# A change to a kernel

A Trainium2 kernel in raw Bass. Each change is traced through the code before it is run; then its result is given, and at the end why.

## The inputs

From the reference program:

~~~python
D_MODEL = 1024
BATCH = 1
SEQ = 512
DEPTH = 1
CHUNK = 128
N_SGU_GROUPS = 8
SGU_WIDTH = D_MODEL
SGU_GROUP_DIM = SGU_WIDTH // N_SGU_GROUPS
N_HEADS = 8
HEAD_DIM = 128
ATTN_WIDTH = N_HEADS * HEAD_DIM
Q_BLOCK = 128
D_FF = -(-8 * D_MODEL // (3 * 256)) * 256
EPS = 1e-6
_IN_SIZES = (SGU_WIDTH, SGU_WIDTH, ATTN_WIDTH, ATTN_WIDTH, ATTN_WIDTH, D_MODEL, D_MODEL, N_HEADS)
IN_WIDTH = sum(_IN_SIZES)
IN_SPLITS = tuple(int(s) for s in np.cumsum(_IN_SIZES)[:-1])
SC_WIDTH = D_MODEL // 4
SC_GROUPS = 4
SC_KERNEL = 3
SB_HEAD_DIM = 64
SB_HEADS = (D_MODEL // 4) // SB_HEAD_DIM
SB_WIDTH = SB_HEADS * SB_HEAD_DIM
SB_BLOCK = 128
SSM_INNER = D_MODEL // 2
SSM_HEAD_DIM = 64
SSM_HEADS = SSM_INNER // SSM_HEAD_DIM
SSM_GROUPS = 2
SSM_STATE = 64
SSM_CONV = 4
SSM_CHUNK = 256
SSM_CONV_DIM = SSM_INNER + 2 * SSM_GROUPS * SSM_STATE
N_BRANCH = 3
FFN_HIDDEN = -(-8 * D_MODEL // (3 * 256)) * 256
NORM_EPS = 1e-6
N_MOD = 6
IN_PROJ = sum(PROJ_SIZES)
def setup_inputs(seed=0):
    out = dict(first_inputs(seed))
    for name, value in second_inputs(seed + 1).items():
        if name != "x":
            out[name + "_2"] = value
    return out
def setup_inputs(seed=0):
    import zlib
    import numpy as np
    out = dict(_drawn_inputs(seed))
    spreads = {}
    factors = {'g_post_mix_2': 3.342,
     'g_pre_ffn_2': 2.841,
     'g_post_ffn_2': 3.59,
     'ssm_conv_b_2': 8.0,
     'ssm_a_log_2': 4.113,
     'ssm_d_2': 7.059,
     'ssm_norm_w_2': 8.0}
    for name, (base, spread) in spreads.items():
        noise = np.random.default_rng([zlib.crc32(name.encode()), seed]).standard_normal(out[name].shape)
        drawn = base * np.exp(spread * noise) if base else spread * noise
        out[name] = __import__('jax').numpy.asarray(drawn.astype(out[name].dtype))
    for name, factor in factors.items():
        out[name] = (out[name] * factor).astype(out[name].dtype)
    return out
~~~

## The kernel

This version passes the check below. Parts that the changes do not touch are left out, as marked.

~~~python
from contextlib import ExitStack
import numpy as np
import concourse.bass as bass
from concourse import mybir
F32 = mybir.dt.float32
F32R = mybir.dt.float32r
ALU = mybir.AluOpType
ACT = mybir.ActivationFunctionType
AX_X = mybir.AxisListType.X
P = 128
TOK = 512
NT = TOK // P
D = 1024
KD = D // P
FF = 2816
KF = FF // P
HEADS = 8
# ... lines 18 to 20 left out
U_COL, VS_COL, Q_COL, K_COL, VA_COL, GA_COL, GB_COL, F_COL = (D * n for n in range(8))
SC_COL, SBQ_COL, SBV_COL, Z_COL, XBC_COL, DT_COL, GATE_COL = 0, 768, 1280, 1536, 2048, 2816, 2824
SB_HEADS = 4
SSM_HD = 64
# ... lines 25 to 27 left out
STREAM = [
    ("q", "F", 4), ("k", "F", 4), ("va", "T", 4), ("gates", "F", 8), ("vs", "T", 4), ("u", "F", 4),
    ("out", "T", 4), ("up", "F", 22), ("down", "D", 12),
    ("sbqk", "F", 2), ("sbv", "V", 1), ("xbc", "F", 3), ("z", "F", 2), ("sc", "F", 3),
    ("merge", "B", 16), ("out2", "T", 4), ("up2", "F", 22), ("down2", "D", 12),
]
def lay_out_stream():
    units, first = [], {}
    raw = [-16, 0]
    full = mid = half = 0
    for stage, kind, count in STREAM:
        first[stage] = len(units)
        for n in range(count):
            u = {"n": len(units), "slot": len(units) % 2, "round": half // 2, "half": half % 2, "kt": 4}
# ... lines 42 to 46 left out
            if kind == "D":
# ... lines 48 to 51 left out
            half += banks // 2
# ... lines 53 to 57 left out
UNITS, FIRST = lay_out_stream()
# ... lines 59 to 73 left out
def build(nc, a, out):
    with ExitStack() as ctx:
# ... lines 76 to 78 left out
        def sem(name):
            return ctx.enter_context(nc.semaphore(name))
# ... lines 81 to 85 left out
        y_down = at("y_down", 48, [P, NT, D])
        x_res = at("x_res", 80, [P, KD, TOK])
        v_att = at("v_att", 80, [P, NT, D])
        v_lo = at("v_lo", 80, [P, NT, D], F32R)
        mrg_hi = at("mrg_hi", 80, [P, KD, TOK], F32R)
        A = 96
        x_in = at("x_in", A + 32, [P, NT, D])
        xn_1 = at("xn_1", A + 0, [P, NT, D])
        xn_2 = at("xn_2", A + 16, [P, NT, D])
# ... lines 95 to 99 left out
        v_sgu = at("v_sgu", A + 16, [P, NT, D])
# ... lines 101 to 111 left out
        y_out = at("y_out", A + 0, [P, NT, D])
# ... lines 113 to 132 left out
        att = at("att", A + 64, [P, 2, TOK])
# ... lines 134 to 158 left out
        M = 184
        ident_r = at("ident", M, [P, P], F32R)
        ident = ident_r[:].bitcast(F32)
# ... lines 162 to 168 left out
        gain_row = at("gain_row", M + 4.5, [P, D])
# ... lines 170 to 174 left out
        to_end = at("to_end", M + 12.5, [HEADS, TOK - P])
        from_start = at("from_start", M + 14.5, [HEADS, TOK - P])
# ... lines 177 to 212 left out
        quad_sel = small("quad_sel", 4)
        power = small("power", 1)
        w_col, whole_col, whole = (at(name, places[0] + kb, [P, n]) for name, kb, n in (
            ("w_col", 0, (NT - 1) * HEADS), ("whole_col", 3 / 32, 8), ("whole", 4 / 32, 8)))
# ... lines 217 to 231 left out
        bank = ctx.enter_context(nc.psum_tensor("bank", [P, 8, 512], F32))
        def sems(*names):
            return [sem(n) for n in names]
        raw_in = sems("raw_in0", "raw_in1")
        raw_first, hi_first, lo_first = sems("raw_first", "hi_first", "lo_first")
        hi_done, lo_done = sems("hi_done", "lo_done")
        acc_full, mid_used = sems("acc_full", "mid_used")
        emptied = sems(*(f"emptied{b}" for b in range(4)))
        dve_chain, act_chain, pool_chain = sems("dve_chain", "act_chain", "pool_chain")
        consts, small_in, small_2_in, gain_1_in = sems("consts", "small_in", "small_2_in", "gain_1_in")
        x_again, wf_split = sems("x_again", "wf_split")
        x_loaded = sems(*(f"x_loaded{t}" for t in range(NT)))
        y_squared, x_squared, y_root, x_root, ln_root = sems("y_squared", "x_squared", "y_root", "x_root", "ln_root")
        xn_a_ready, xn_b_ready, tr_ready = sems("xn_a_ready", "xn_b_ready", "tr_ready")
        h_hi_done, h_lo_done, stats_done, var_ready = sems("h_hi_done", "h_lo_done", "stats_done", "var_ready")
        gain_in, x_added, stored, sq_shifted = sems("gain_in", "x_added", "stored", "sq_shifted")
# ... lines 248 to 253 stand in the diff
        score_ready, score_added, max_ready, prob_ready, prob_scaled = sems(
            "score_ready", "score_added", "max_ready", "prob_ready", "prob_scaled")
        c_spread, c_kept = sems("c_spread", "c_kept")
        pt_ready, pt_hi_done, pt_lo_done, pv_done, head_out, gated_b = sems(
            "pt_ready", "pt_hi_done", "pt_lo_done", "pv_done", "head_out", "gated_b")
        v_hi_done, v_lo_done, b_sp_in = sems("v_hi_done", "v_lo_done", "b_sp_in")
        wsp_tr, wsp_done, v_normed, sgu_ready = sems("wsp_tr", "wsp_done", "v_normed", "sgu_ready")
        merged, merged_hi, merged_lo = sems("merged", "merged_hi", "merged_lo")
        act_hi_done, act_lo_done = sems("act_hi_done", "act_lo_done")
        pads_zero, conv_even, conv_odd, silu_x, z_silu = sems("pads_zero", "conv_even", "conv_odd", "silu_x", "z_silu")
        qk_hi_done = sem("qk_hi_done")
        z2_ready, ln_done, sp_ready, e_ready, att_ready, att_lo_done, v2_hi_done, av_done = sems(
            "z2_ready", "ln_done", "sp_ready", "e_ready", "att_ready", "att_lo_done", "v2_hi_done", "av_done")
        sp_full, sp_hi_done = sems("sp_full", "sp_hi_done")
        sb_summed, sb_hi_done, sb_lo_done = sems("sb_summed", "sb_hi_done", "sb_lo_done")
        short_done, sc_hi_done, sc_lo_done = sems("short_done", "sc_hi_done", "sc_lo_done")
        xs_turned, xs_done, xs_hi_done, xs_lo_done, cb_ready, cb_done = sems(
            "xs_turned", "xs_done", "xs_hi_done", "xs_lo_done", "cb_ready", "cb_done")
        xw_done, xw_hi_done, xw_lo_done, b_zero, b_turned, b_hi_done, b_lo_done = sems(
            "xw_done", "xw_hi_done", "xw_lo_done", "b_zero", "b_turned", "b_hi_done", "b_lo_done")
        c_sel_done = sem("c_sel_done")
        row_apart, row_exp, row_w_ready, c_row_ready, c_ready2, c_hi_done, c_lo_done = sems(
            "row_apart", "row_exp", "row_w_ready", "c_row_ready", "c_ready2", "c_hi_done", "c_lo_done")
        states_in, state_ready, state_hi_done, state_lo_done = sems("states_in", "state_ready", "state_hi_done", "state_lo_done")
        dec_ready, dec_done, g_ready, g_hi_done, g_lo_done, ys_done, y_head = sems(
            "dec_ready", "dec_done", "g_ready", "g_hi_done", "g_lo_done", "ys_done", "y_head")
        y_gated, sq_done, ss_ready, ms2_ready, rr_ready = sems("y_gated", "sq_done", "ss_ready", "ms2_ready", "rr_ready")
        rr_diags, rr_spread = sems("rr_diags", "rr_spread")
        y_normed, ssm_hi_done, ssm_lo_done = sems("y_normed", "ssm_hi_done", "ssm_lo_done")
        m2_ready, m2_hi_done, m2_lo_done = sems("m2_ready", "m2_hi_done", "m2_lo_done")
        def wait(eng, s, value):
            if not isinstance(value, int) or value > 0:
                eng.wait_ge(s, value)
# ... lines 287 to 297 left out
        def wait_emptied(eng, n, b, pace=STILL):
            u = UNITS[n]
            wait(eng, emptied[2 * u["half"] + b], u["round"] + 1 + pace.by(pace.rounds))
        def ktiles(t, k, width):
            return t[:, :].rearrange("p (k c) -> p k c", c=width)[:, 0:k, :]
        class Chain:
            def __init__(self, eng, s):
                self.eng, self.sem, self.count, self.turn, self.each = eng, s, 0, None, 0
            def then(self, ins):
                self.count += 1
                ins.then_inc(self.sem, 1)
                self.wait()
            def wait(self):
                v = self.count if self.turn is None else self.count + self.turn * self.each
                self.eng.wait_ge(self.sem, v)
# ... lines 313 to 319 left out
        n_qk2, n_v2, n_x, n_z, n_sc = (FIRST[s] for s in ("sbqk", "sbv", "xbc", "z", "sc"))
# ... lines 321 to 323 left out
        ATT_TASKS = [(h, i) for h in range(HEADS) for i in range(NT)]
        SB_TASKS = [(h, j) for h in range(SB_HEADS) for j in reversed(range(NT))]
        SSD_HEADS = [0, 4, 1, 5, 2, 6, 3, 7]
        SSD_PAIRS = [0, 2, 1, 3]
        PAIR_DONE = [3, 4, 7, 8]
        CHUNKS = [slice(P * j, P * j + P) for j in range(NT)]
# ... lines 330 to 337 stand in the diff
        DVE_LAST = "m0 x0 m1 x1 m2 x2 m3 x3"
        ACT_LAST = "q0 e0 q1 e1 q2 e2 q3 e3"
        def steps(order):
            return [(step[0], int(step[1])) for step in order.split()]
        HALVES = [slice(0, 512), slice(512, 1024)]
        def strips(ap):
            return ap.rearrange("p (s n) -> p s n", n=256)
        def x_part(t, half):
            k = 4 * (t % 2) + 2 * half
            return x_res[:, k:k + 2, 256 * (t // 2):256 * (t // 2) + 256]
        def y_part(k, t, half):
            if k == 1:
                return y_strips[:, 2 * t:2 * t + 2, 256:512] if half == 0 else strips(y_second[:, t, :])
            return strips((y_down if k == 3 else y_out)[:, t, HALVES[half]])
        def token_half(g):
            return slice(256 * g, 256 * g + 256)
        def turned_b(cols):
            return bank[:, 4, 0:TOK - P].rearrange("p (c n) -> p c n", n=P)[:, :, cols]
# ... lines 356 to 361 left out
        def att_cols(task):
            o = 384 * (task % 2)
            return slice(o, o + WIDTH[SB_TASKS[task][1]])
        def pt_blocks(t, i):
            return t[:, P * i:P * i + PT_STEP * (i + 1)].rearrange("p (j n) -> p j n", n=PT_STEP)[:, :, 0:P]
        def pt_row(t, j):
            return t[:, PT_STEP * j + P * j:PT_STEP * j + TOK]
        UPPER, LOWER = slice(0, SSM_HD), slice(SSM_HD, P)
        def sb_rows(h):
# ... lines 371 to 376 stand in the diff
        wf_raw, wf2_raw = ktiles(wf, KD, 8), ktiles(wf2, KD, 8)
        block = ctx.enter_context(nc.Block())
        @block.sync
        def _(sp):
            def kview(name):
                return a[name][0].rearrange("(k p) n -> p k n", p=P)
            w_in, w_in2 = kview("w_in"), kview("w_in_2")
            def free(n, pace=STILL):
                wait(sp, lo_done, n - 1 + pace.by(pace.units))
            def load(n, dst, src):
                sp.dma_start(dst, src).then_inc(raw_in[UNITS[n]["slot"]], 16)
# ... lines 388 to 398 left out
            def stream_f(n0, w, col0, turns):
                with sp.Fori(0, turns) as i:
                    for j in range(2):
                        load_f(n0 + j, w, 512 * i + (col0 + 256 * j), pair_pace(i))
            def stream_t(n0, w, col0):
                with sp.Fori(0, 2) as c:
                    for j in range(2):
                        load_t(n0 + j, w, 4 * j, 512 * c + col0, chunk_pace(c))
            def stream_up(n0, wg, wu, up_col):
                with sp.Fori(0, KF // 2) as i:
# ... lines 409 to 413 left out
            def stream_down(n0, w):
                with sp.Fori(0, 2) as c:
# ... lines 416 to 419 left out
            def load_small():
# ... lines 421 to 431 left out
                with nc.allow_non_contiguous_dma(reason="a few thousand scalars, once"):
                    for dst, src in loads:
                        sp.dma_start(dst, src).then_inc(small_in, 16)
            def load_small_2():
# ... lines 436 to 444 left out
                for half in range(2):
                    loads.append((d_col[64 * half:64 * half + 64, :],
                                  a["ssm_d_2"][0].rearrange("(t h) -> h t", h=2)[half].partition_broadcast(64)))
                assert len(loads) == SMALL_2
                with nc.allow_non_contiguous_dma(reason="a few thousand scalars, once"):
                    for dst, src in loads:
                        sp.dma_start(dst, src).then_inc(small_2_in, 16)
            def next_gain(name, k):
                wait_emptied(sp, POST_UNIT[k - 1], 3)
                sp.dma_start(gain_row[:], a[name][0].partition_broadcast(P)).then_inc(gain_in, 16)
# ... lines 455 to 461 stand in the diff
                        sp.dma_start(gain_1[:], column("mix_pre_g")).then_inc(gain_1_in, 16)
            load(n_q, r[:, 4:8, :], w_in[:, 4:8, Q_COL:Q_COL + 256])
            load_f(n_q + 1, w_in, Q_COL + 256)
            load_f(n_q + 2, w_in, Q_COL + 512)
            load_small()
# ... lines 467 to 472 left out
            sp.wait_ge(head_out, HEADS)
            sp.dma_start(b_sp[:], a["b_spatial"][0].partition_broadcast(P)).then_inc(b_sp_in, 16)
            stream_f(n_u, w_in, U_COL, 2)
            stream_t(n_out, kview("w_out"), 0)
            sp.wait_ge(merged, KD)
            sp.dma_start(x_in[:], x_v).then_inc(x_again, 16)
# ... lines 479 to 489 left out
            for j in range(3):
                load_f(n_sc + j, w_in2, SC_COL + 256 * j)
            w_sc2, w_sb2, w_ssm2 = kview("w_sc_out_2"), kview("w_sb_out_2"), kview("w_ssm_out_2")
            for p in range(4):
                n = n_mg + 4 * p + 3
                for g in range(3):
                    load_f(n - 3 + g, w_in2, 256 * p + (GATE_COL + D * g))
# ... lines 497 to 507 left out
            for t in range(NT):
                for half, cols in enumerate(HALVES):
                    sp.wait_ge(x_added, 8 * 3 + 2 * t + half + 1)
                    sp.dma_start(strips(out_v[t][:, cols]), x_part(t, half)).then_inc(stored, 16)
            sp.wait_ge(stored, 32 * NT)
        @block.gpsimd
        def _(gp):
# ... lines 515 to 537 left out
            then(gp.tensor_tensor(head_sel[:], ident[:, 0:HEADS], ident[:, 32:32 + HEADS], ALU.add))
            gp.tensor_tensor(start_sel[:], ident[:, 64:64 + HEADS], ident[:, 96:96 + HEADS], ALU.add)
            gp.tensor_tensor(quad_sel[0:HEADS, :], ident[0:HEADS, 0:4], ident[0:HEADS, 4:8], ALU.add)
            eye = ident[0:HEADS, 0:HEADS].rearrange("p (g q) -> p g q", q=4)
# ... lines 542 to 631 left out
        def _(act):
            then = Chain(act, act_chain).then
            def split(n, pace=STILL, part=None):
                if n >= len(UNITS):
                    return
                u = UNITS[n]
                s, size = u["slot"], 512 * u["kt"]
                wait(act, raw_in[s], u["raw"] + pace.by(pace.raw[s]))
                wait_used(act, n - 2, pace)
                cols = slice(0, size) if part is None else slice(size // 2 * part, size // 2 * (part + 1))
                ins = act.copy(w_hi[s][:, cols], raw[s][:, cols])
                if part != 0:
                    ins.then_inc(hi_done, 1)
            def square(dst, src, where):
                return act.activation(dst, src, ACT.Square, scale=float(D) ** -0.5, accum_out=where)
            def first_half(n, c, j):
                wait(act, raw_in[UNITS[n]["slot"]], UNITS[n]["raw"])
                wait_used(act, n - 2)
# ... lines 650 to 656 stand in the diff
                if shift is None:
                    ins = act.activation(dst, src, ACT.Copy, scale=scale)
                elif k % 2 == 0:
                    ins = act.activation(dst, src, ACT.Identity, bias=shift[:, k:k + 1], scale=scale)
                else:
# ... lines 662 to 665 left out
            def post_norm(k, n0, units, xn, gain, shift):
# ... lines 667 to 678 left out
                for what, t in steps(ACT_LAST if k == 3 else ACT_STEPS):
# ... lines 680 to 686 left out
                    elif what == "s":
                        for half in range(2):
                            act.wait_ge(x_added, 8 * k + 2 * t + half + 1)
                            square(y_part(k, t, half), x_part(t, half),
                                   sq_x[:, NT * half + t:NT * half + t + 1]).then_inc(x_squared, 1)
                    elif what == "n":
# ... lines 693 to 695 left out
                        act.activation(strips(xn[:, t, 0:512]), x_part(t, 0), ACT.Copy,
                                       scale=inv_rms[:, t:t + 1]).then_inc(xn_a_ready, 1)
                    elif what in "ab":
# ... lines 699 to 701 left out
                        else:
                            split(n, part=1)
# ... lines 704 to 707 left out
            def take(n, b, dst, pace=STILL, func=ACT.Copy, scale=1.0):
                wait_full(act, n, b, pace)
                act.activation(dst, bank[:, 2 * UNITS[n]["half"] + b, :], func, scale=scale).then_inc(
                    emptied[2 * UNITS[n]["half"] + b], 1)
# ... lines 712 to 731 left out
                        tile(n0 + 2 + j, act_hi[:, bass.ds(2 * i + (j + 2), 1), :].rearrange("p a n -> p (a n)"), j, pace)
            def softplus_tail():
                rb = row_b[0:HEADS, :]
                then(act.activation(rb, row_a[0:HEADS, :], ACT.Abs))
                then(act.activation(rb, rb, ACT.Exp, scale=-1.0))
# ... lines 737 to 744 stand in the diff
                    act.copy(w_hi[0][:, 0:1024], raw[0][:, 0:1024]).then_inc(hi_first, 1)
                elif what == "b" and t == 0:
                    first_half(n_q + 1, 0, 1)
                elif what in "ab":
                    split(n_q + (what == "b"), part=1)
# ... lines 750 to 753 left out
            for j in range(4):
# ... lines 755 to 757 left out
                if j == 1:
# ... lines 759 to 763 left out
                    then(act.activation(a_neg[0:HEADS, :], a_log[0:HEADS, :], ACT.Exp))
# ... lines 765 to 792 left out
            for s, (h, i) in enumerate(ATT_TASKS):
                n, w = n_g + h, P * (i + 1)
                act.wait_ge(max_ready, s + 1)
                act.activation(prob[:, s % 2, 0:w], prob[:, s % 2, 0:w], ACT.Exp, bias=neg_max[:, s % 2:s % 2 + 1],
# ... lines 797 to 804 left out
                if i < 2:
                    split(n + 1, part=i)
# ... lines 807 to 825 left out
            for j in range(2):
                if j > 0:
                    split(n_qk2 + j + 1)
                for f in range(2):
                    o = bank[:, 2 * UNITS[n_qk2 + j]["half"] + f, :]
# ... lines 831 to 847 left out
            for s in range(len(SB_TASKS) + 1):
                last_quarters = SB_QUARTERS[s - 1] if s > 0 else []
                if s < len(SB_TASKS):
# ... lines 851 to 855 left out
                    then(act.activation(t[:, 0:w], t[:, 0:w], ACT.Exp, scale=-1.0))
# ... lines 857 to 859 left out
                if s == 6:
                    act.wait_ge(row_apart, 1)
                    act.activation(to_end[:], to_end[:], ACT.Exp)
                    act.activation(from_start[:], from_start[:], ACT.Exp).then_inc(row_exp, 1)
                for q in last_quarters:
                    if q % 4 == 3:
                        split(n_x + q // 4 + 2, part=0)
                if s < len(SB_TASKS):
                    act.wait_ge(sp_full, s + 1)
                    wait(act, e_ready, NT * h)
                    act.copy(sp_hi[:, START[j]:START[j] + w], t[:, 0:w]).then_inc(sp_hi_done, 1)
                if s > 0:
# ... lines 872 to 878 stand in the diff
                    act.wait_ge(row_lin, 2)
                    softplus_tail()
                if s in SB_SUMS:
                    sb_hi_part(SB_SUMS.index(s))
                for q in last_quarters:
                    m = q // 4
                    if q % 4 == 1:
                        take(n_x + m, 0, xbc_raw[:, 2 * m, PAD:PAD + TOK] if m < 3 else z_t[:, 2 * m - 6, :])
                    if q % 4 == 3:
                        split(n_x + m + 2, part=1)
# ... lines 889 to 896 left out
            take(n_sc, 0, sc_raw[:, 0, PAD:PAD + TOK])
            act.preload_act_table(ACT.Exp)
            def decays(i):
                act.wait_ge(dec_ready, i + 1)
                wait(act, ys_done, i - 2)
                for j, cols in enumerate(CHUNKS):
                    o = HEADS * j + SSD_HEADS[i]
                    ins = act.activation(decay[i % 3][:, cols], bank[:, dec_bank(i), cols], ACT.Exp, bias=nacs_col[:, o:o + 1])
# ... lines 905 to 921 left out
            for g in range(2):
                cols = slice(SSM_HD * g, SSM_HD * g + SSM_HD)
                ins = act.copy(bt_hi[:, :, g, cols], turned_b(cols))
# ... lines 925 to 928 left out
            split(n_sc + 2)
# ... lines 930 to 937 left out
            for i in range(1, len(SSD_HEADS) + 1):
# ... lines 939 to 943 left out
                if i == 2:
                    take(n_sc + 1, 0, sc_raw[:, 2, PAD:PAD + TOK])
                if i in (3, 4):
                    split(n_mg, part=i - 3)
            take(n_sc + 2, 0, sc_raw[:, 4, PAD:PAD + TOK])
# ... lines 949 to 982 left out
        def _(dve):
            chain = Chain(dve, dve_chain)
            then = chain.then
            def split(n, pace=STILL, part=None):
                if n >= len(UNITS):
                    return
                u = UNITS[n]
                s, size = u["slot"], 512 * u["kt"]
                wait(dve, hi_done, n + 1 + pace.by(pace.units))
                cols = slice(0, size) if part is None else slice(size // 2 * part, size // 2 * (part + 1))
                ins = dve.tensor_tensor(w_lo[s][:, cols], raw[s][:, cols], w_hi[s][:, cols].bitcast(F32), ALU.subtract)
                if part != 0:
                    ins.then_inc(lo_done, 1)
            def take(n, b, dst, pace=STILL):
                wait_full(dve, n, b, pace)
                dve.tensor_copy(dst, bank[:, 2 * UNITS[n]["half"] + b, :]).then_inc(emptied[2 * UNITS[n]["half"] + b], 1)
# ... lines 999 to 1025 left out
            def post_norm(k, n0, units, old, xn, gain, shift):
                def gain_bank(c, t):
                    dve.wait_ge(y_squared, 8 * k + NT * c + t + 1)
                    dve.tensor_tensor(y_part(k, t, c), strips(bank[:, t, :]), strips(gain_row[:, HALVES[c]]),
# ... lines 1030 to 1045 left out
                for what, t in steps(DVE_LAST if k == 3 else DVE_STEPS):
                    if what == "m":
                        gain_bank(1, t)
                    elif what == "x":
# ... lines 1050 to 1058 left out
                        for half in range(2):
                            was = strips(old[:, t, HALVES[half]]) if k == 0 else x_part(t, half)
                            dve.scalar_tensor_tensor(x_part(t, half), y_part(k, t, half), inv_rms[:, t:t + 1], was,
                                                     ALU.mult, ALU.add).then_inc(x_added, 1)
                    elif what == "n":
# ... lines 1064 to 1066 left out
                        dve.tensor_scalar(strips(xn[:, t, 512:]), x_part(t, 1), inv_rms[:, t:t + 1], None,
                                          ALU.mult).then_inc(xn_b_ready, 1)
                    elif what in "ab":
# ... lines 1070 to 1072 left out
                        else:
                            split(n, part=1)
# ... lines 1075 to 1078 left out
            def value_stats(c):
                for t in range(NT):
                    wait_emptied(dve, n_vs + 1, t, chunk_pace(c))
                    ins = dve.bn_stats(bn6[:, 6 * c + 12 * t:6 * c + 12 * t + 6], v_sgu[:, t, HALVES[c]])
                ins.then_inc(stats_done, 1)
            def hidden(n0, which):
                def tile(n, m_hi, m_lo, j, pace):
# ... lines 1086 to 1088 left out
                    up = 2 * UNITS[n]["half"] + 1
# ... lines 1090 to 1118 left out
            for what, t in steps(DVE_HEAD):
                if what == "n":
                    dve.wait_ge(x_root, t + 1)
                    for cols, ready in zip(HALVES, (xn_a_ready, xn_b_ready)):
                        dve.tensor_scalar(xn_1[:, t, cols], x_in[:, t, cols], inv_rms[:, t:t + 1], None, ALU.mult).then_inc(ready, 1)
                elif what in "ab" and t == 0:
                    first_half(n_q + (what == "b"), 0, int(what == "b"))
                elif what in "ab":
                    split(n_q + (what == "b"), part=1)
# ... lines 1128 to 1131 left out
            for j in range(4):
                if j > 0:
                    split(n_q + j + 1)
                b = 2 * UNITS[n_q + j]["half"] + 1
# ... lines 1136 to 1145 left out
            ra, rb = row_a[0:HEADS, :], row_b[0:HEADS, :]
            dve.wait_ge(row_mm, 1)
            then(dve.tensor_scalar(ra, bank[0:HEADS, 4, :], bias_f[0:HEADS, :], None, ALU.add))
            dve.tensor_tensor(ra, ra, bank[32:32 + HEADS, 4, :], ALU.add).then_inc(row_lin, 1)
            split(n_va + 1)
            dve.wait_ge(row_ln, 1)
            then(dve.scalar_tensor_tensor(ra, ra, 0.0, rb, ALU.min, ALU.subtract))
            then(dve.tensor_tensor_scan(rb, ra, ra, 0.0, ALU.add, ALU.bypass))
            then(dve.tensor_scalar(ra, rb, -1.0, None, ALU.mult))
            split_rows(ra, c_rows)
# ... lines 1156 to 1160 left out
            for s in range(len(ATT_TASKS) + 3):
# ... lines 1162 to 1182 left out
                if s < len(ATT_TASKS) and i in (1, 2):
                    split(n_g + h + 1, part=i - 1)
# ... lines 1185 to 1225 left out
            post_norm(0, n_out, 2, x_in, xn_2, gain_2, None)
# ... lines 1227 to 1232 left out
            for j in range(2):
                if j > 0:
                    split(n_qk2 + j + 1)
                for f in range(2):
                    b = 2 * UNITS[n_qk2 + j]["half"] + f
# ... lines 1238 to 1248 left out
            for t in range(NT):
                heads = slice(SB_HEADS * t, SB_HEADS * t + SB_HEADS)
# ... lines 1251 to 1274 left out
            for s in range(len(SB_TASKS) + 2):
                if s < len(SB_TASKS):
# ... lines 1277 to 1279 left out
                    sp, j_cols = sp_tmp[:, s % 2, 0:w], slice(lo, lo + w)
                    dve.scalar_tensor_tensor(sp, z[:, 0:w], 0.0, sp, ALU.max, ALU.add).then_inc(sp_full, 1)
                if 3 <= s < 15:
                    convolve(2 * ((s - 3) // CONV_K), CONV_K - 1 - (s - 3) % CONV_K)
                if s < len(SB_TASKS):
                    dve.wait_ge(sp_hi_done, s + 1)
                    dve.tensor_tensor(sp_lo[:, j_cols], sp, sp_hi[:, j_cols].bitcast(F32), ALU.subtract).then_inc(sp_ready, 1)
                if 1 <= s <= len(SB_TASKS):
                    dve.wait_ge(att_ready, s)
                    dve.tensor_tensor(att_lo[:, att_cols(s - 1)], att[:, (s - 1) % 2, 0:WIDTH[SB_TASKS[s - 1][1]]],
# ... lines 1290 to 1296 left out
                if s == 1:
                    dve.wait_ge(row_mm, 2)
                    then(dve.tensor_scalar(ra, bank[0:HEADS, 7, :], bias_dt[0:HEADS, :], None, ALU.add))
                    dve.tensor_tensor(ra, ra, bank[32:32 + HEADS, 7, :], ALU.add).then_inc(row_lin, 1)
                if s == 3:
                    dve.wait_ge(row_ln, 2)
                    then(dve.scalar_tensor_tensor(ra, ra, 0.0, rb, ALU.max, ALU.add))
                    then(dve.tensor_scalar(rb, ra, a_neg[0:HEADS, :], -1.0, ALU.mult, ALU.mult))
                    dve.tensor_tensor_scan(rb, rb, rb, 0.0, ALU.add, ALU.bypass).then_inc(row_ready, 1)
                if s == 4:
                    dve.wait_ge(row_ready, 1)
                    for j2 in range(NT - 1):
                        end = rb[:, P * j2 + P - 1:P * j2 + P]
# ... lines 1310 to 1322 stand in the diff
                for q in SB_QUARTERS[s - 1] if 0 < s <= len(SB_TASKS) else []:
                    m = q // 4
# ... lines 1325 to 1330 stand in the diff
            dve.tensor_copy(dt_col[:], bank[:, 5, 0:NT * HEADS])
            dve.tensor_copy(w_col[:], bank[:, 5, 2 * NT * HEADS:(3 * NT - 1) * HEADS])
            dve.tensor_copy(whole_col[:], bank[:, 5, 3 * NT * HEADS:3 * NT * HEADS + 8])
            dve.tensor_scalar(nacs_col[:], bank[:, 5, NT * HEADS:2 * NT * HEADS], -1.0, None, ALU.mult).then_inc(cols_ready, 1)
            dve.wait_ge(av_done, len(SB_TASKS))
            dve.memset(sc_raw[:, 2:4, 0:PAD], 0.0).then_inc(pads_zero, 1)
            def split_start_rows():
                rows = from_start[:]
# ... lines 1339 to 1362 left out
            for g in range(2):
                cols = slice(SSM_HD * g, SSM_HD * g + SSM_HD)
                ins = dve.tensor_tensor(bt_lo[:, :, g, cols], turned_b(cols), bt_hi[:, :, g, cols].bitcast(F32), ALU.subtract)
            ins.then_inc(b_lo_done, 1)
            take(n_sc, 1, sc_raw[:, 1, PAD:PAD + TOK])
# ... lines 1368 to 1387 left out
            def finish_head(i):
                h = SSD_HEADS[i]
                c, rows = h // 2, slice(SSM_HD * (h % 2), SSM_HD * (h % 2) + SSM_HD)
# ... lines 1391 to 1402 left out
            split(n_sc + 2, part=0)
# ... lines 1404 to 1407 left out
            state_lo_part(0, bank[:, 6, 0:256])
            for c in (1, 2):
                was = bank[:, 6, 0:256] if c == 1 else states[1][:]
                added = bank[:, 6, 256:512] if c == 1 else bank[:, 7, 0:256]
                then(dve.tensor_tensor(by_quad(states[c][:]), by_quad(was),
# ... lines 1413 to 1421 stand in the diff
                if i > 2:
                    finish_head(i - 3)
                g_lo_part(i - 1)
                if i < len(SSD_HEADS):
                    if i % 2 == 0:
                        c_lo_part(i // 2)
                    scores(i)
                if i == 2:
                    take(n_sc + 1, 1, sc_raw[:, 3, PAD:PAD + TOK])
                if i == 4:
                    c_selector(3)
                if i in (5, 7):
                    split(n_mg, part=(i - 5) // 2)
# ... lines 1435 to 1439 left out
            take(n_sc + 2, 1, sc_raw[:, 5, PAD:PAD + TOK])
            split(n_mg + 1)
            wait_emptied(dve, n_sc + 1, 0)
            wait_emptied(dve, n_sc + 1, 1)
            wait_emptied(dve, n_sc + 2, 0)
            wait_emptied(dve, n_sc + 2, 1)
            wait_emptied(dve, n_sc, 0)
            wait_emptied(dve, n_sc, 1)
# ... lines 1448 to 1461 left out
            for q in range(2 * NT):
                ins = dve.tensor_scalar(rr_diag[:, q, :], ident[:], rr_ssm[:, q:q + 1], None, ALU.mult)
# ... lines 1464 to 1504 left out
        def _(pe):
# ... lines 1506 to 1509 left out
            def feature_part(n, f, k):
                u = UNITS[n]
                hi, lo = ktiles(w_hi[u["slot"]], 8, 256), ktiles(w_lo[u["slot"]], 8, 256)
                fs = slice(P * f, P * f + P)
                ins = three_passes(bank[:, 2 * u["half"] + f, :], hi[:, k, fs], lo[:, k, fs], h_hi[:, k, :], h_lo[:, k, :],
# ... lines 1515 to 1517 left out
            def feature_tile(n, f, pace=STILL, ks=range(KD)):
                u = UNITS[n]
                if ks[0] == 0:
                    wait(pe, lo_done, n + 1 + pace.by(pace.units))
                    wait(pe, emptied[2 * u["half"] + f], u["round"] + pace.by(pace.rounds))
# ... lines 1523 to 1526 left out
            def half_part(n, f, k, g):
                u, ts = UNITS[n], token_half(g)
                hi, lo = ktiles(w_hi[u["slot"]], 8, 256), ktiles(w_lo[u["slot"]], 8, 256)
                fs = slice(P * f, P * f + P)
                return three_passes(bank[:, 2 * u["half"] + f, ts], hi[:, k, fs], lo[:, k, fs], h_hi[:, k, ts], h_lo[:, k, ts],
                                    k == 0, k == KD - 1)
            def first_pair(c, xn, n0):
                for n in (n0, n0 + 1):
                    pe.wait_ge(lo_first, 2 * c + (n - n0) + 1)
                    for f in range(2):
                        wait(pe, emptied[2 * UNITS[n]["half"] + f], UNITS[n]["round"])
                    for part in range(2):
                        if part == 1:
                            wait(pe, lo_done, n + 1)
                        for f in range(2):
                            for k in range(4 * part, 4 * part + 4):
                                pe.wait_ge(h_lo_done, 2 * KD * c + k + 1)
                                half_part(n, f, k, 0)
                        if part == 0 and n > n0:
                            turn_half(c, xn, 1)
                for n in (n0, n0 + 1):
                    for part in range(2):
                        for f in range(2):
                            for k in range(4 * part, 4 * part + 4):
                                pe.wait_ge(h_lo_done, 2 * KD * c + KD + k + 1)
                                ins = half_part(n, f, k, 1)
                            if part == 1:
# ... lines 1554 to 1559 left out
            def token_unit(n, x_hi, x_lo, k0, first, last, pace, width=512, tiles=range(NT)):
# ... lines 1561 to 1564 left out
                for t in tiles:
                    ts = slice(P * t, P * t + P)
# ... lines 1567 to 1575 left out
            def out_chunks(n0, x_hi, x_lo, there, c, xn, gate=None):
# ... lines 1577 to 1582 left out
                last_pair(n0 + 2, x_hi, x_lo, c, xn)
# ... lines 1584 to 1594 left out
                    token_unit(n0 + j, act_hi, act_lo, u["k0"], j % 6 == 0, j == 5, STILL)
                    if j == 8:
                        pe.wait_ge(mod_out, 3)
                        mod_columns(3)
                last_pair(n0 + 10, act_hi, act_lo, 2, xn_1)
            def turn_half(c, xn, g):
# ... lines 1601 to 1607 stand in the diff
                        ins = pe.transpose(bank[:, 4 + k % 4, o:o + P], xn[:, t, P * k:P * k + P], ident[:])
                        if t % 2 == 1:
                            ins.then_inc(tr_ready, 1)
            def last_pair(n0, x_hi, x_lo, c, xn):
                first = UNITS[n0 - 1]["used"][0] == "full"
                for g in range(2):
                    for n in (n0, n0 + 1):
                        u = UNITS[n]
                        k0 = u["k0"] if "k0" in u else 4 * (n - n0)
                        hi, lo = ktiles(w_hi[u["slot"]], 4, 512), ktiles(w_lo[u["slot"]], 4, 512)
                        wait(pe, lo_done, n + 1)
                        for t in (2 * g, 2 * g + 1):
# ... lines 1620 to 1628 stand in the diff
                                ins.then_inc(acc_full, 1)
                        if n == n0 and g == 1:
                            ins.then_inc(mid_used, 1)
            def narrow(b):
                both = ktiles(wf_both, KD, 40)
                for k in range(KD):
# ... lines 1635 to 1642 left out
                ins.then_inc(mod_read, 1)
            def mod_gate(pair, b):
                pe.wait_ge(mod_summed, 2 * pair + 2)
                for w in range(2):
                    ins = pe.matmul(bank[:, b + w, :], ones[:], mod_acc[:, w, :], start=True, stop=True)
                ins.then_inc(mod_read, 1)
# ... lines 1649 to 1654 stand in the diff
            f_pairs(n_k, 2)
            pe.wait_ge(wf_split, 2)
            pe.wait_ge(consts, 2)
            narrow(4)
            for c in range(2):
                for j in range(2):
# ... lines 1661 to 1670 left out
            for s in range(len(ATT_TASKS) + 2):
# ... lines 1672 to 1682 left out
                if 1 <= s <= len(ATT_TASKS):
# ... lines 1684 to 1686 left out
                    for j in range(i + 1):
                        ins = pe.transpose(bank[:, 6, P * j:P * j + P], prob[:, b, P * j:P * j + P], ident[:])
                    ins.then_inc(pt_ready, 1)
                if s >= 2 and ATT_TASKS[s - 2][1] == NT - 1:
# ... lines 1691 to 1694 left out
                    for j in range(NT):
                        o, vs = bank[:, 7, P * j:TOK], slice(P * h, P * h + P)
# ... lines 1697 to 1701 left out
            for g in range(HEADS):
                ins = pe.transpose(bank[:, 4 + g // 4, P * (g % 4):P * (g % 4) + P], w_sp[:, g, :], ident[:])
# ... lines 1704 to 1736 left out
            for t in range(NT):
                wait_emptied(pe, n_v2, t)
            def eighth(r):
                feature_tile(n_x + r // 8, (r // 4) % 2, ks=range(2 * (r % 4), 2 * (r % 4) + 2))
            for s in range(len(SB_TASKS) + 2):
# ... lines 1742 to 1748 stand in the diff
                              skip_group_check=True).then_inc(z2_ready, 1)
                    eighth(5 * s // 2)
                if 1 <= s <= len(SB_TASKS):
                    (h, j), o = SB_TASKS[s - 1], bank[:, 4 + (s - 1) % 2, :]
                    w = WIDTH[j]
                    pe.wait_ge(sp_ready, s)
                    for j2 in range(j + 1, NT):
                        for sp in (sp_hi, sp_lo):
                            pe.matmul(o[:, P * (j2 - j):w], neg_ones[:], sp[:, START[j2]:START[j2] + WIDTH[j2]],
                                      start=False, stop=False, skip_group_check=True)
                    for sp in (sp_hi, sp_lo):
                        ins = pe.matmul(o[:, 0:w], neg_suffix[:], sp[:, START[j]:START[j] + w], start=False, stop=sp is sp_lo,
# ... lines 1761 to 1764 left out
                if s >= 2:
                    h, j = SB_TASKS[s - 2]
                    if s == len(SB_TASKS) + 1:
                        feature_tile(n_sc, 0)
# ... lines 1769 to 1773 left out
                    for part in (att_hi, att_lo):
                        ins = pe.matmul(bank[:, 6 + h % 2, P * j:TOK], v2[:, SB_HEADS * j + h, :], part[:, att_cols(s - 2)],
                                        start=(j == NT - 1 and part is att_hi), stop=(j == 0 and part is att_lo),
# ... lines 1777 to 1782 left out
            for r, row in ((0, row_a), (1, row_b)):
                for j in range(NT):
                    o = HEADS * (NT * r + j)
                    pe.transpose(bank[:, 5, o:o + HEADS], row[0:HEADS, P * j:P * j + P], ident[0:HEADS, 0:HEADS])
            pe.wait_ge(row_w_ready, 2)
            for j in range(NT - 1):
                o = HEADS * (2 * NT + j)
                pe.transpose(bank[:, 5, o:o + HEADS], to_end[:, CHUNKS[j]], ident[0:HEADS, 0:HEADS])
            o = 3 * NT * HEADS
            for g in range(2):
                ins = pe.matmul(bank[SSM_HD * g:SSM_HD * g + SSM_HD, 5, o:o + 8], group_sel[0:HEADS, g:g + 1].to_broadcast([HEADS, SSM_HD]),
                                whole[0:HEADS, :], start=True, stop=True)
            ins.then_inc(rows_turned, 1)
            feature_tile(n_sc, 1)
# ... lines 1797 to 1799 left out
            for j in range(NT):
                for c in range(4):
                    ins = pe.transpose(bank[:, 4 + j, P * c:P * c + P], xs_t[:, c, P * j:P * j + P], ident[:])
                ins.then_inc(xs_turned, 1)
            left = [(n_sc + 1 + r // 16, (r // 8) % 2, r % 8) for r in range(32)]
# ... lines 1805 to 1825 left out
            def head_products(i):
                h, q, g = SSD_HEADS[i], i // 2, i % 2
                xc = slice(SSM_HD * h, SSM_HD * h + SSM_HD)
                st_rows, sc = slice(SSM_HD * g, SSM_HD * g + SSM_HD), slice(SSM_HD * q, SSM_HD * q + SSM_HD)
# ... lines 1830 to 1832 left out
                for j, cols in enumerate(CHUNKS):
                    o = bank[0:SSM_HD, 6 + g, cols]
                    hi, lo = g_hi[:, i % 2, cols], g_lo[i % 3][:, cols]
# ... lines 1836 to 1838 left out
                for j, cols in enumerate(CHUNKS[1:]):
                    o = bank[0:SSM_HD, 6 + g, cols]
# ... lines 1841 to 1847 left out
            for j in range(NT - 1):
                ins = pe.transpose(bank[:, 4, CHUNKS[j]], xs_t[:, 4, CHUNKS[j]], ident[:])
            ins.then_inc(b_turned, 1)
            for g in range(2):
                rows = slice(SSM_HD * g, SSM_HD * g + SSM_HD)
                pe.wait_ge(xw_done, g + 2)
                for cols in CHUNKS:
                    ins = pe.matmul(bank[:, 5 + g, cols], xs_t[rows, 4, cols], xs_t[rows, 5, cols], start=True, stop=True)
# ... lines 1856 to 1864 left out
            for c in range(NT - 1):
                pe.wait_ge(xw_lo_done, c + 1)
                for g in range(2):
                    xc = slice(256 * g, 256 * g + 256)
# ... lines 1869 to 1887 left out
            def branches(n, pace):
# ... lines 1889 to 1891 left out
                for f in range(2):
                    fs = slice(P * f, P * f + P)
# ... lines 1894 to 1947 left out
~~~

## The check

Each version is built for the chip and then run in the instruction-level simulator with its race detector on. The run must end, and the outputs must be finite and agree with the reference within bounds. A version can fail by a data race, a semaphore race, a deadlock, NaN or inf, wrong values, a read of memory that it has not written, or a refusal by the build. The simulator fills memory that was never written with NaN and refuses most reads of bytes that still belong to an earlier tile.

## Change 1, to the kernel above

~~~diff
--- before.py
+++ after.py
@@ -248,6 +248,7 @@
         c_ready, mod_zero, mod_b_in, mod_summed = sems("c_ready", "mod_zero", "mod_b_in", "mod_summed")
         mod_w_in = sems("mod_w_in0", "mod_w_in1")
         mod_read, mod_out = sems("mod_read", "mod_out")
+        z2_read = sem("z2_read")
         row_mm, row_lin, row_ln, row_ready, rows_turned, cols_ready = sems(
             "row_mm", "row_lin", "row_ln", "row_ready", "rows_turned", "cols_ready")
         rows_split = sem("rows_split")
@@ -330,8 +331,8 @@
         SB_SUMS = (9, 13, 15)
         SB_QUARTERS = [range(5 * s // 4, 5 * (s + 1) // 4) for s in range(len(SB_TASKS))]
         MOD_PAIRS = [(0, 1), (2, 3), (6, 7), (8, 9), (4, 5), (10, 11)]
-        DVE_STEPS = "m0 m1 x0 x1 n0 n1 a0 a1 h0 h1 h2 m2 h3 h4 h5 m3 h6 h7 x2 b0 x3 b1 n2 n3 g0 g1 g2 g3 g4 g5 g6 g7"
-        ACT_STEPS = "q0 q1 s0 s1 n0 n1 a0 a1 h0 h1 h2 q2 h3 h4 h5 q3 h6 h7 b0 b1 s2 s3 n2 n3 g0 g1 g2 g3 g4 g5 g6 g7"
+        DVE_STEPS = "m0 m1 x0 x1 n0 n1 a0 a1 h0 h1 h2 m2 h3 h4 h5 m3 h6 h7 x2 b0 x3 n2 n3 b1 g0 g1 g2 g3 g4 g5 g6 g7"
+        ACT_STEPS = "q0 q1 s0 s1 n0 a0 n1 a1 h0 h1 h2 q2 h3 h4 h5 q3 h6 h7 b0 b1 s2 s3 n2 n3 g0 g1 g2 g3 g4 g5 g6 g7"
         POOL_STEPS = "p0 p1 r0 r1 p2 p3 r2 r3"
         DVE_HEAD = "n0 n1 a0 h0 h1 h2 h3 a1 h4 h5 h6 h7 b0 n2 n3 b1 g0 g1 g2 g3 g4 g5 g6 g7"
         ACT_HEAD = "s0 s1 a0 h0 h1 h2 h3 a1 h4 h5 h6 h7 b0 s2 s3 b1 g0 g1 g2 g3 g4 g5 g6 g7"
@@ -371,6 +372,7 @@
             return slice(SSM_HD * (h % 2), SSM_HD * (h % 2) + SSM_HD)
         def turned(k, g):
             return bank[:, 4 + k % 4, 256 * (k // 4):256 * (k // 4) + 256]
+        WARM = 32
         POST_UNIT = [n_out + 3, n_dn + 11, n_out2 + 3, n_dn2 + 11]
         SMALL, SMALL_2 = 9, 14
         wf_hi, wf_lo = ktiles(wf_both, KD, 40)[:, :, 0:8], ktiles(wf_both, KD, 40)[:, :, 32:40]
@@ -455,7 +457,8 @@
             x_v = a["x"][0].rearrange("(t p) n -> p t n", p=P)
             r = ktiles(raw[0], 8, 256)
             for t in range(NT):
-                sp.dma_start(x_in[:, t, :], x_v[:, t, :]).then_inc(x_loaded[t], 16)
+                for cols in HALVES if t < 2 else [slice(0, D)]:
+                    sp.dma_start(x_in[:, t, cols], x_v[:, t, cols]).then_inc(x_loaded[t], 16)
                 if t == 1:
                     sp.dma_start(r[:, 0:4, :], w_in[:, 0:4, Q_COL:Q_COL + 256]).then_inc(raw_first, 16)
                     with nc.allow_non_contiguous_dma(reason="a few hundred scalars, once"):
@@ -650,7 +653,7 @@
                 s = UNITS[n]["slot"]
                 act.copy(w_hi[s][:, 0:1024], raw[s][:, 0:1024]).then_inc(hi_first, 1)
             def hi_part(c, gain, shift, k, g):
-                act.wait_ge(tr_ready, 2 * KD * c + KD * g + k % 4 + 5)
+                act.wait_ge(tr_ready, 2 * KD * c + KD * g + 2 * (k % 4) + 2)
                 if k > 3:
                     act.wait_ge(h_lo_done, 2 * KD * c + KD * g + k - 3)
                 scale, src, dst = gain[:, k:k + 1], turned(k, g), h_hi[:, k, token_half(g)]
@@ -737,8 +740,9 @@
                 act.activation(rb, rb, ACT.Ln, bias=1.0).then_inc(row_ln, 1)
             for what, t in steps(ACT_HEAD):
                 if what == "s":
-                    act.wait_ge(x_loaded[t], 16)
                     for half, cols in enumerate(HALVES):
+                        if half == 0 or t < 2:
+                            act.wait_ge(x_loaded[t], 16 * (half + 1))
                         square(xn_1[:, t, cols], x_in[:, t, cols], sq_x[:, NT * half + t:NT * half + t + 1]).then_inc(x_squared, 1)
                 elif what == "a" and t == 0:
                     act.wait_ge(raw_first, 16)
@@ -872,7 +876,8 @@
                     w = WIDTH[SB_TASKS[s - 1][1]]
                     act.wait_ge(e_ready, s)
                     wait(act, att_lo_done, s - 2)
-                    then(act.activation(att[:, (s - 1) % 2, 0:w], bank[:, 4 + (s - 1) % 2, 0:w], ACT.Exp))
+                    act.activation(att[:, (s - 1) % 2, 0:w], bank[:, 4 + (s - 1) % 2, 0:w], ACT.Exp).then_inc(z2_read, 1)
+                    act.wait_ge(z2_read, s)
                     wait(act, av_done, s - 2)
                     act.copy(att_hi[:, att_cols(s - 1)], att[:, (s - 1) % 2, 0:w]).then_inc(att_ready, 1)
                 if s == 2:
@@ -1310,13 +1315,6 @@
                         dve.tensor_scalar(to_end[:, CHUNKS[j2]], rb[:, CHUNKS[j2]], -1.0, end, ALU.mult, ALU.add)
                         ins = dve.tensor_scalar(from_start[:, CHUNKS[j2]], rb[:, CHUNKS[j2 + 1]], end, None, ALU.subtract)
                     ins.then_inc(row_apart, 1)
-                if s == 8:
-                    dve.wait_ge(row_exp, 1)
-                    dve.tensor_tensor(to_end[:], to_end[:], ra[:, 0:TOK - P], ALU.mult).then_inc(row_w_ready, 1)
-                    for c in range(2):
-                        end = from_start[:, P * c + P - 1:P * c + P]
-                        ins = dve.tensor_scalar(whole[0:HEADS, 4 * c:4 * c + 4], quad_sel[0:HEADS, :], end, None, ALU.mult)
-                    ins.then_inc(row_w_ready, 1)
                 for q in SB_QUARTERS[s - 2] if s > 1 else []:
                     if q % 4 == 3:
                         split(n_x + q // 4 + 2, part=1)
@@ -1325,6 +1323,13 @@
                     if q % 4 == 3:
                         take(n_x + m, 1, xbc_raw[:, 2 * m + 1, PAD:PAD + TOK] if m < 3 else z_t[:, 2 * m - 5, :])
                         split(n_x + m + 2, part=0)
+                if s == 8:
+                    dve.wait_ge(row_exp, 1)
+                    dve.tensor_tensor(to_end[:], to_end[:], ra[:, 0:TOK - P], ALU.mult).then_inc(row_w_ready, 1)
+                    for c in range(2):
+                        end = from_start[:, P * c + P - 1:P * c + P]
+                        ins = dve.tensor_scalar(whole[0:HEADS, 4 * c:4 * c + 4], quad_sel[0:HEADS, :], end, None, ALU.mult)
+                    ins.then_inc(row_w_ready, 1)
             sum_head(SB_HEADS - 1)
             sb_lo_part(SB_HEADS - 1)
             dve.wait_ge(rows_turned, 1)
@@ -1413,9 +1418,9 @@
                                        whole_col[:, 4 * c - 4:4 * c].unsqueeze(2).broadcast_to([P, 4, SSM_HD]), ALU.mult))
                 dve.tensor_tensor(states[c][:], states[c][:], added, ALU.add).then_inc(state_ready, 1)
                 dve.wait_ge(state_ready, c)
+            split(n_sc + 2, part=1)
             for c in (1, 2):
                 state_lo_part(c, states[c][:])
-            split(n_sc + 2, part=1)
             for i in range(1, len(SSD_HEADS) + 1):
                 if i % 2 == 0 and i < len(SSD_HEADS):
                     c_product(i // 2)
@@ -1601,7 +1606,7 @@
                 if g == 1:
                     pe.wait_ge(h_lo_done, 2 * KD * c + KD)
                 for t in (2 * g, 2 * g + 1):
-                    for k in range(KD):
+                    for k in (0, 4, 1, 5, 2, 6, 3, 7):
                         if k % 4 == 0:
                             pe.wait_ge((xn_a_ready, xn_b_ready)[k // 4], NT * c + t + 1)
                         o = 256 * (k // 4) + P * (t % 2)
@@ -1620,9 +1625,9 @@
                             ts = slice(P * t, P * t + P)
                             if n == n0 and first:
                                 wait(pe, emptied[t], u["round"])
-                            if n > n0 and t == NT - 1:
-                                turn_half(c, xn, 0)
                             for k in range(4):
+                                if n > n0 and t == NT - 2 and k == 3:
+                                    turn_half(c, xn, 0)
                                 ins = three_passes(bank[:, t, :], x_hi[:, k0 + k, ts], x_lo[:, k0 + k, ts], hi[:, k, :], lo[:, k, :],
                                                    first and n == n0 and k == 0, n > n0 and k == 3)
                             if n > n0:
@@ -1649,6 +1654,8 @@
             def head_row(h):
                 return head_sel[:, h:h + 1].to_broadcast([P, P])
             pe.wait_ge(consts, 1)
+            for n in range(WARM):
+                pe.transpose(bank[:, 4, 0:P], ident[:], ident[:])
             turn_half(0, xn_1, 0)
             first_pair(0, xn_1, n_q)
             f_pairs(n_q + 2, 1)
@@ -1742,7 +1749,7 @@
                 if s < len(SB_TASKS):
                     h, j = SB_TASKS[s]
                     w = WIDTH[j]
-                    wait(pe, att_ready, s - 1)
+                    wait(pe, z2_read, s - 1)
                     pe.matmul(bank[:, 4 + s % 2, 0:w], k_st_hi[h][:, P * j:P * j + P], q_st[h][:, P * j:TOK], start=True, stop=False)
                     pe.matmul(bank[:, 4 + s % 2, 0:w], k_st_lo[h][:, P * j:P * j + P], q_st[h][:, P * j:TOK], start=False, stop=True)
                     pe.matmul(bank[:, 4 + s % 2, 0:P], ident_r[:], mask_strict[:], start=False, stop=True,
~~~

### Trace

1. The diff, in order:
 - New semaphore `z2_read`.
 - `DVE_STEPS`: `b1` moves behind `n2 n3`. `ACT_STEPS`: `a0` moves between `n0` and `n1`.
 - `WARM = 32`.
 - Sync: `x_in` for t = 0 and 1 is loaded as two 512-column DMAs, both on `x_loaded[t]`.
 - ACT `hi_part`: the `tr_ready` threshold changes from `k % 4 + 5` to `2 * (k % 4) + 2`.
 - ACT head, step `s`: waits `x_loaded[t]` at 16, then at 32 for t < 2.
 - ACT attention: the exponential out of banks 4 and 5 signals `z2_read` instead of `act_chain`.
 - DVE: the `s == 8` block moves behind the takes and splits of that step.
 - DVE: `split(n_sc + 2, part=1)` moves ahead of two `state_lo_part` calls.
 - PE `turn_half`: k order becomes 0,4,1,5,2,6,3,7.
 - PE `last_pair`: the turn moves into t = 2, ahead of k = 3.
 - PE: 32 warm-up transposes into bank 4.
 - PE scores: wait on `z2_read` instead of `att_ready`.

2. `DVE_STEPS`. Can `n2` wait for something behind `b1`? `n2` needs the root of x, which needs ACT `s2`. ACT runs its own `b0 b1` earlier, and its split waits on `raw_in` and `wait_used`, not on DVE's `b1`. In `first_pair` the PE calls `turn_half(c, xn, 1)` after part 0 of the second unit and only then waits `lo_done` at n + 1. `n2 n3` before `b1` therefore follows the PE's own order, and no cycle appears.

3. `ACT_STEPS`. `a0` now stands before `n1`, and `n1` feeds the turn in the last pair. `a0` handles the next stage's first unit, whose n - 2 is the first unit of the last pair. Its `mid_used` comes at `n == n0 and g == 1`, before the PE enters the second unit's g = 1 tiles and the moved turn. Its raw data was already needed before `q2` and `q3` in the old order, so the load cannot stand behind a gain load that waits for bank 3. This closes.

4. Input loads. The new line is `for cols in HALVES if t < 2 else [slice(0, D)]:` with `sp.dma_start(x_in[:, t, cols], x_v[:, t, cols]).then_inc(x_loaded[t], 16)`. For t = 0 the sync queue issues columns 0:512 and then 512:1024 with no wait between, both adding 16 to `x_loaded[0]`. The same holds for t = 1, and only after its pair does the `raw_first` load follow. For t = 2 and 3 there is one DMA.

5. The reader. ACT at t = 0, half = 0 runs `act.wait_ge(x_loaded[t], 16 * (half + 1))`, that is ≥ 16, and then squares `x_in[:, 0, 0:512]`. At half = 1 it waits ≥ 32. Question: does 16 mean that the first half has landed? The Trainium skill's page "DMA: Bandwidth & Descriptors" says that a DMA's engines each post their own +1 and finish independently. It also says that two DMAs in flight on one semaphore let a wait for the first pass on the second's early completions. With 128 partitions k is 16. Suppose 15 engines finished DMA 0 and one of them also finished its share of DMA 1: the value is 16 while eight partitions of columns 0:512 are still missing. The same page says that two DMAs on one queue are not ordered in their completion.

6. Does another line close this? The wait of 16 is ACT's first use of `x_loaded[0]`, and nothing on ACT earlier observes DMA 0. `step s` at t = 1 repeats the pattern on `x_loaded[1]`. The waits at 32 are total counts and sound. DVE `n0` reads `x_in` only after `x_root`, which follows both halves. The wait at 16 can thus be met by different increments, and the read of the first half is unordered with its writer. The other printed groups with several DMAs on one semaphore, such as `stored`, are waited for at the full total, here `32 * NT`; `x_loaded` itself had one DMA per semaphore before. This fault is open.

7. `turn_half` and `hi_part`. At odd t each transpose adds 1. In the new order k = 0 and 4 give 1 and 2, k = 1 and 5 give 3 and 4, and k = 3 and 7 give 7 and 8. Bank 4 + k % 4 holds both k and k + 4, complete at 2 * (k % 4) + 2. For k = 2 that is 6, and for k = 7 it is 8. The `k % 4 == 0` test still waits for `xn_a_ready` at k = 0 and `xn_b_ready` at k = 4, ahead of 5, 6 and 7. PE writes and ACT reads stay apart by bank.

8. `last_pair`. The turn now runs before k = 3 of t = 2. It writes banks 4 to 7 while bank 2's sum is open. The zero region is one bank, so bank 2's bits survive. It waits for xn of t = 0 and 1. These come from `acc_full` of g = 0, and `n0 n1` precede `m2` and `q2`, so delaying `acc_full` of t = 2 makes no cycle.

9. `z2_read`. ACT at s adds 1 after reading bank 4 + (s-1) % 2, then waits for s before `att_hi` reads `att`. PE at s waits s - 1: at s = 2 the value 1 says task 0's exponential has left bank 4; at s = 15 the value 14 covers task 13 in bank 5. `Chain.count` simply has fewer increments and stays consistent.

10. DVE `s == 8`: `row_exp` comes from ACT at s = 6, and the printed PE wait `row_w_ready` at 2 stands after the loop. The moved `split(n_sc + 2, part=1)` needs ACT's `split(n_sc + 2)`, printed before ACT's head loop. Some ACT lines between are left out, but nothing printed makes them wait on `state_lo_part`.

11. Warm-up: `ident` is ready through `consts` ≥ 1. All 32 transposes and the following turn write bank 4 from one engine, which starts and completes matmuls in program order. No one reads bank 4 until `tr_ready`.

12. Weighing: the reordered turns, the steps and `z2_read` close by their counts. The split input load does not: `x_loaded[0]` at 16 is ambiguous between two in-flight DMAs at the very start of the run. The accompanying stale read is the same defect seen as data, but the shared count itself is present on every schedule. The forecast is a semaphore race, met first at the head of ACT.

Verdict before the run: it fails with a semaphore race (chance of passing: 6 in 100).

### Result

The version failed with a semaphore race.

~~~text
SemaphoreRace: Activation (I-1775) waits for semaphore $122 x_loaded0 >= 16, which can be met by SP (I-215) (incremented it to 16) and also by SP (I-216) (incremented it to 32): on hardware the wait may pass after either.
~~~

## Trying a fix

Steps 4 to 6 found it: I-215 and I-216 are the two DMAs for t = 0, both adding to `x_loaded0`, and ACT's wait of 16 cannot tell them apart. t = 1 has the same slip. A repair needs a semaphore per half, which keeps the early square.

~~~diff
--- before.py
+++ after.py
@@ -242,4 +242,5 @@
         x_again, wf_split = sems("x_again", "wf_split")
         x_loaded = sems(*(f"x_loaded{t}" for t in range(NT)))
+        x_half = sems("x_half0", "x_half1")
         y_squared, x_squared, y_root, x_root, ln_root = sems("y_squared", "x_squared", "y_root", "x_root", "ln_root")
         xn_a_ready, xn_b_ready, tr_ready = sems("xn_a_ready", "xn_b_ready", "tr_ready")
@@ -458,6 +459,7 @@
             r = ktiles(raw[0], 8, 256)
             for t in range(NT):
-                for cols in HALVES if t < 2 else [slice(0, D)]:
-                    sp.dma_start(x_in[:, t, cols], x_v[:, t, cols]).then_inc(x_loaded[t], 16)
+                for half, cols in enumerate(HALVES if t < 2 else [slice(0, D)]):
+                    landed = x_half[t] if t < 2 and half == 0 else x_loaded[t]
+                    sp.dma_start(x_in[:, t, cols], x_v[:, t, cols]).then_inc(landed, 16)
                 if t == 1:
                     sp.dma_start(r[:, 0:4, :], w_in[:, 0:4, Q_COL:Q_COL + 256]).then_inc(raw_first, 16)
@@ -743,5 +745,5 @@
                     for half, cols in enumerate(HALVES):
                         if half == 0 or t < 2:
-                            act.wait_ge(x_loaded[t], 16 * (half + 1))
+                            act.wait_ge(x_half[t] if t < 2 and half == 0 else x_loaded[t], 16)
                         square(xn_1[:, t, cols], x_in[:, t, cols], sq_x[:, NT * half + t:NT * half + t + 1]).then_inc(x_squared, 1)
                 elif what == "a" and t == 0:
~~~

Each of the six `x_in` loads is now waited for at 16 on a semaphore that only it increments before that wait, so neither count is ambiguous. Both halves are seen before `x_root`. The new risk is the number of semaphores: the printed list holds about 150, `x_loaded0` is $122, and two more should still stay below 256. The turns, steps and `z2_read` close by their counts, though left-out lines may hide a second fault. Chance of passing: 83 in 100.

The patched version passed the check.

The pass confirms that the counts no longer clash and that two more semaphores fit; the patched version was not run on a chip. It cures the fault, adds no order beyond the need and gives up no part of the change. "A repair needs a semaphore per half" is too strong: a wait on the sync queue between the two DMAs would also do, at the price of their overlap. That both halves precede `x_root` rests on left-out lines.

## Why change 1 failed

The deciding rule is in the Trainium skill's page "DMA: Bandwidth & Descriptors": a DMA's engines finish independently, so two DMAs in flight must not share a semaphore when an intermediate count is waited for. Before the change, one DMA per `x_loaded[t]` protected these lines.

A chip could be harmed too: the page reports stale partitions read under this pattern. A stale read here was not run.

The trace in hindsight. The forecast of the trace was right. Steps 4 and 5 decided it. Step 6 is false where it says "The other printed groups with several DMAs on one semaphore, such as `stored`, are waited for at the full total": `raw_in` takes many loads per slot and is waited for at the running value `u["raw"] + pace.by(pace.raw[s])`, its loads presumably being paced by `lo_done` through `free`, whose calls are in left-out lines. The patched version keeps the turn order, the `tr_ready` thresholds, `z2_read`, the warm-up transposes and the moved DVE blocks, so those doubts close for the simulator. Steps 3, 10 and 11 leaned partly on left-out lines (gain load, ACT waits, the increments of `consts`).

To carry over. When one DMA load is cut into several on the same semaphore so that a reader can start earlier, check whether any wait uses a count below the full total while the pieces are in flight together; pieces that are in flight together and waited for one by one need a semaphore each.
